# A change to a kernel

A Trainium2 kernel in raw Bass. Each change is traced through the code before it is run; then its result is given, and at the end why.

## The inputs

From the reference program:

~~~python
D_MODEL = 1024
BATCH = 1
SEQ = 256
DEPTH = 2
N_MIXERS = 2
N_HEADS = 16
HEAD_DIM = D_MODEL // N_HEADS
MOBA_BLOCK = 256
MOBA_TOPK = 3
Q_CHUNK = 32
ROPE_THETA = 10000.0
CONV_WIDTH = 3
D_FF = 2816
RMS_EPS = 1e-6
NEG_INF = -1e30
N_CONV_LAYERS = (DEPTH + 1) // 2
N_ATTN_LAYERS = DEPTH // 2
DEPTH_2 = 1
HEAD_DIM_2 = 64
Q_BLOCK = 128
EPS = 1e-6
NEG = -1e30
FORCE_SCORE = 1e4
SB_HEADS = 8
SB_W = SB_HEADS * HEAD_DIM_2
NSA_HEADS = 8
NSA_GROUPS = 2
NSA_HPG = NSA_HEADS // NSA_GROUPS
NSA_W = NSA_HEADS * HEAD_DIM_2
NSA_KV_W = NSA_GROUPS * HEAD_DIM_2
CMP_LEN = 32
CMP_STRIDE = 16
SEL_BLOCK = 64
SEL_TOPN = 4
WINDOW = 256
HGRN_HEADS = 4
HGRN_DK = 128
HGRN_DV = 128
HGRN_K_W = HGRN_HEADS * HGRN_DK
HGRN_V_W = HGRN_HEADS * HGRN_DV
HGRN_CHUNK = 64
N_BRANCH = 3
IN_SPLITS = (SB_W, SB_W, SB_W, NSA_W, 6 * NSA_KV_W, 3 * NSA_HEADS, HGRN_K_W, HGRN_K_W, HGRN_V_W, HGRN_V_W, N_BRANCH * D_MODEL)
IN_WIDTH = sum(IN_SPLITS)
PEER_HEADS = 8
PEER_NKEYS = 128
PEER_TOPK = 16
def setup_inputs(seed=0):
    out = dict(first_inputs(seed))
    for name, value in second_inputs(seed + 1).items():
        if name != "x":
            out[name + "_2"] = value
    return out
def setup_inputs(seed=0):
    import zlib
    import numpy as np
    out = dict(_drawn_inputs(seed))
    spreads = {}
    factors = {'ffn_norm': 3.174,
     'norm_mix_2': 6.92,
     'norm_ffn_2': 64.0,
     'nsa_cmp_pe_2': 31.928,
     'hgrn_norm_2': 24.224,
     'norm_final_2': 8.1}
    for name, (base, spread) in spreads.items():
        noise = np.random.default_rng([zlib.crc32(name.encode()), seed]).standard_normal(out[name].shape)
        drawn = base * np.exp(spread * noise) if base else spread * noise
        out[name] = jnp.asarray(drawn.astype(out[name].dtype))
    for name, factor in factors.items():
        out[name] = (out[name] * factor).astype(out[name].dtype)
    return out
~~~

## The kernel

This version passes the check below. Parts that the changes do not touch are left out, as marked.

~~~python
import numpy as np
import concourse.bass as bass
from concourse import mybir
F32 = mybir.dt.float32
F32R = mybir.dt.float32r
F16 = mybir.dt.float16
U32 = mybir.dt.uint32
ALU = mybir.AluOpType
ACT = mybir.ActivationFunctionType
AX = mybir.AxisListType
P = 128
T = 256
D = 1024
KD = D // P
FF = 2816
NF = FF // P
HD = 64
EPS = 1e-6
NEG = -1e30
SCALE = HD ** -0.5
RING = 3
LEVELS = [1 << l for l in range(8)]
NKEY = 128
TOPK = 16
PH = 8
CMP = 16
SC3 = 384
# ... lines 28 to 44 left out
class Step:
    def __init__(self, s, stride=0, i=None):
        self.s, self.stride, self.i = s, stride, i
    def lin(self, a, b=0):
        v = a * self.s + b
        return v if self.i is None else self.i * (a * self.stride) + v
    def mod(self, n, a=1, b=0):
        assert self.i is None or (a * self.stride) % n == 0
        return (a * self.s + b) % n
class Chain:
    def __init__(self, eng, sem):
        self.eng, self.sem, self.n, self.per, self.i = eng, sem, 0, 0, None
# ... lines 57 to 66 left out
def steps(eng, chain, lo, hi, body, fn, first=0, per=0):
    n = lo
    while n < min(first, hi):
        fn(Step(n))
        n += 1
    turns = (hi - n) // body
    if turns > 1:
        with eng.Fori(0, turns) as i:
            if chain is not None:
                at = chain.n
                chain.i, chain.per = i, per * body
            for u in range(body):
                fn(Step(n + u, body, i))
            if chain is not None:
                assert chain.n - at == per * body, (chain.n - at, per, body)
                chain.n = at + per * body * turns
                chain.i = None
        n += body * turns
    while n < hi:
        fn(Step(n))
        n += 1
def chunk_plan():
    at, out = 0, {}
# ... lines 90 to 96 left out
CH = chunk_plan()
UP0, DOWN0 = CH["peer"], CH["peer"] + NKEY
HALF = NKEY // 2
# ... lines 100 to 105 left out
def build(nc, stream, xT, par, con, alibi_t, wg, wcmpk, wcmpv, peT, subk, fin2, y):
    def sem(name):
        return nc.alloc_semaphore(name)
    def sb(name, shape, dt=F32):
        return nc.alloc_sbuf_tensor(name, shape, dt)
    base = (nc.sbuf_base + 63) // 64 * 64
# ... lines 112 to 129 left out
        def take(self, *dims, parts=P, dt=F32):
            o = self.at
            size = int(np.prod(dims)) // (2 if dt == F16 else 1)
            self.at += (size + 7) // 8 * 8
            assert self.at <= self.end, (self.at, self.end)
            return at(o, *dims, parts=parts, dt=dt)
    l_ = Area(0)
    raw = l_.take(RING, D)
    w_hi, w_lo = l_.take(RING, D, dt=F32R), l_.take(RING, D, dt=F32R)
    x = l_.take(KD, T)
    O_HH = l_.at
# ... lines 141 to 143 left out
    ones, eps, g_both, r_tok = l_.take(T), l_.take(1), l_.take(KD), l_.take(2)
    O_NORM = l_.at
# ... lines 146 to 149 left out
    def con_(name, n=None):
        o = COFF[name]
        return cons[:, o:o + (n or dict(CPARTS)[name])]
# ... lines 153 to 155 left out
    ps = nc.alloc_psum_tensor("ps", [P, 8, 512], F32)
    acc = ps[:, 0:4, :]
# ... lines 158 to 173 left out
    O_OT = m_.at
# ... lines 175 to 189 left out
    wk_s, wv_s = c_.take(16, HD), c_.take(16, HD)
    pe_s = c_.take(32, parts=HD)
# ... lines 192 to 194 left out
    st_s, st_l = at(O_OT, 8, SC3), at(O_OT + 8 * SC3, 8, SC3)
    assert O_OT + 16 * SC3 <= O_HF
    s_ = Area(SCR)
    alibi = s_.take(8, SC3)
# ... lines 199 to 205 left out
    h_o = g_.take(4, T)
# ... lines 207 to 213 left out
    emap = at(A0, NKEY, T)
    assert A0 + T * NKEY <= END
    t_ = Area(A0 + HALF * T, A0 + NKEY * T)
    O_TQ = t_.at
    t_q, t_s = t_.take(PH, T), t_.take(32, NKEY)
    t_1 = at(O_TQ, P // 2, TOPK, 2, dt=F16)
    t_b, t_if = t_.take(32, TOPK), t_.take(32, TOPK, 2, dt=F16)
    t_i = t_.take(32, TOPK).bitcast(U32)
    t_c = t_.take(16, TOPK * TOPK)
    t_g = t_.take(16, TOPK)
    t_w, t_wi, t_wj = (t_.take(16, TOPK).bitcast(U32) for _ in range(3))
# ... lines 225 to 231 stand in the diff
    gate_part = b_.take(2, T, dt=F16)
    iota_b = b_.take(P, 2, dt=F16)
    hot_b, hot_a = b_.take(GT // 2, P, 2, dt=F16), b_.take(2, GT // 2, HALF, 2, dt=F16)
    ez = [(z_hi, z_lo), (at(O_NORM, T, dt=F32R), at(O_NORM + T, T, dt=F32R))]
    y_out = at(O_HH, 2, D)
    fin_row = at(O_HH + 2 * D, D)
    y_sum, y_mean, y_r = (at(O_HH + 3 * D + 8 * i, 2) for i in range(3))
    s_x = sem("x_loaded")
    s_gain = sem("first_weights_loaded")
    s_par = sem("params_loaded")
    s_con = sem("constants_loaded")
# ... lines 243 to 249 stand in the diff
    s_ones = sem("ones_written")
    x_part = sem("x_part_updated")
    sq_part = sem("square_ready")
# ... lines 253 to 271 left out
    z_ready = sem("z_ready")
# ... lines 273 to 276 left out
    s_read = sem("scores_read")
# ... lines 278 to 290 left out
    hg_dve_s, hg_pe_s, hg_act_s = sem("hgrn_vector_stage"), sem("hgrn_tensor_stage"), sem("hgrn_scalar_stage")
# ... lines 292 to 296 left out
    tk_pe, tk_act, tk_dve = sem("topk_tensor_stage"), sem("topk_scalar_stage"), sem("topk_vector_stage")
# ... lines 298 to 300 left out
    tok_done, tok_sum, tok_scaled = sem("token_half_summed"), sem("token_square_sum"), sem("token_mean_square")
    tok_mean, tok_rms, y_normed = sem("token_mean_recip"), sem("token_rms_recip"), sem("y_part_normed")
    s_fin = sem("final_weight_loaded")
    NCH = CH["end"]
    ZB = {"sc": 0, "ffn0": KD, "ffn1": KD + NF, "merge": KD + 2 * NF, "peer": 2 * KD + 2 * NF}
# ... lines 306 to 320 left out
        steps(sp, None, 1, NCH, RING, one, first=4 * RING)
    def split_hi(act, st, a, b):
# ... lines 323 to 327 left out
        nc.scalar.activation(w_hi[:, r, :], raw[:, r, :], ACT.Copy).then_inc(hi_done, 1)
# ... lines 329 to 338 left out
    def walk_act(act, st, a, b):
        act.wait_ge(chunk_done, st.lin(a, b + 1))
# ... lines 341 to 347 left out
    def arrived(pe, st, a, b):
        r = st.mod(RING, a, b)
        pe.wait_ge(lo_done[r], lo_count(st, a, b))
        return r
    def exact(out, lhs, rhs, start, stop, **kw):
        nc.tensor.matmul(out, lhs[0], rhs[0], start=start, stop=False, **kw)
        nc.tensor.matmul(out, lhs[0], rhs[1], start=False, stop=False, **kw)
        return nc.tensor.matmul(out, lhs[1], rhs[0], start=False, stop=stop, **kw)
    def transposed(out, v, unit):
        return nc.tensor.transpose(out, v, unit)
    def wt(r, k):
        return w_hi[:, r, k * P:k * P + P], w_lo[:, r, k * P:k * P + P]
    def up(pe, slot, out, k0=0, nk=KD, rhs=(h_hi, h_lo), r0=0, inc=True, hwait=None):
        for k in range(nk):
            if hwait is not None and k % 2 == 0:
                pe.wait_ge(h_part, hwait + k // 2 + 1)
            ins = exact(out, wt(slot, k0 + k), (rhs[0][:, r0 + k, :], rhs[1][:, r0 + k, :]), k == 0, k == nk - 1)
        if inc:
            ins.then_inc(chunk_done, 1)
    def down(pe, slot, src, first, final):
        for o in range(KD):
            ins = exact(acc[:, o // 2, (o % 2) * T:(o % 2) * T + T], wt(slot, o), src, first and o % 2 == 0,
                        final, skip_group_check=True)
            if final and o % 2 and o < KD - 1:
                ins.then_inc(pair_done, 1)
        ins.then_inc(chunk_done, 1)
    def up_at(name, per, j, u):
# ... lines 375 to 413 stand in the diff
                nc.vector.scalar_tensor_tensor(y_out[:, c, f], acc_tok[:, c, f], y_r[:, c:c + 1], fin_row[:, f],
                                               ALU.mult, ALU.mult).then_inc(y_normed, 1)
    def keep_clock_pe(n, b, cols=T):
        for _ in range(n):
            nc.tensor.matmul(ps[:, b, 0:cols], ones[:, 0:P], ones[:, 0:cols], start=True, stop=True)
    def sums_pe(pe, i, k):
        pe.wait_ge(sq_part, 4 * i + k + 1)
        for j in (2 * k, 2 * k + 1):
            ins = nc.tensor.matmul(ps[:, 7, 0:T], ones[:, 0:P], sq[:, j, :], start=(j == 0), stop=(j == 7))
        if k == 3:
            ins.then_inc(sum_ready, 1)
    def first_pe(pe, i, slot, out, beside=True):
        hi_, lo_ = wide[i]
        for k in range(4):
# ... lines 428 to 430 left out
            for j in (2 * k, 2 * k + 1):
                ins = exact(out, wt(slot, j), (hi_[:, j, :], lo_[:, j, :]), j == 0, j == KD - 1)
        ins.then_inc(chunk_done, 1)
    def folded_pe(v, b):
        for j in range(2):
            ins = nc.tensor.matmul(ps[:, b, 0:T], ones[:, 0:P], v[:, j, :], start=j == 0, stop=j == 1)
        ins.then_inc(sum_ready, 1)
    def r_tok_pe(pe, n, row=rstd):
        pe.wait_ge(r_ready, n)
        for c in range(2):
            ins = nc.tensor.matmul(ps[:, 3, c:c + 1], row[:, c * P:c * P + P], ident[:, 0:1], start=c == 0, stop=c == 1,
                                   skip_group_check=True)
# ... lines 443 to 447 left out
    def gated_pe(pe, name, n, ups, body, free, free_base, i):
        def one(st):
            if st.s < n:
                if st.s >= 2:
                    pe.wait_ge(free, st.lin(1, free_base - 1))
                for u in range(ups):
                    slot = arrived(pe, st, *up_at(name, ups + 1, st.s, u))
# ... lines 455 to 463 left out
            if st.s >= 2:
                pe.wait_ge(z_ready, st.lin(1, ZB[name] - 1))
                r = arrived(pe, st, *down_at(name, ups + 1, n, st.s))
                down(pe, r, gz[st.mod(2)], st.s == 2, st.s == n + 1)
        steps(pe, None, 0, n, body, one, first=3)
# ... lines 469 to 482 left out
    def root_act(act, n):
        act.wait_ge(sum_ready, n + 1)
        nc.scalar.activation(norm_t[:, :], ps[:, 7, 0:T], ACT.Sqrt, bias=eps[:, 0:1], scale=1.0 / D).then_inc(rms_ready, 1)
# ... lines 486 to 546 left out
        both = cons[:, o:o + 2 * T].rearrange("p (a t) -> p a t", a=2)
# ... lines 548 to 550 left out
    def residual_add_dve(dve, stage, last, k):
        if k < 3:
            dve.wait_ge(pair_done, 3 * stage + k + 1)
        else:
            dve.wait_ge(chunk_done, last)
        nc.vector.tensor_tensor(x[:, 2 * k:2 * k + 2, :], x[:, 2 * k:2 * k + 2, :],
                                acc[:, k, :].rearrange("p (a t) -> p a t", a=2), ALU.add).then_inc(x_part, 1)
# ... lines 558 to 560 left out
    def split_pe(pe):
        g, c = TC["p_split"], CH["p_split"]
        for n in range(16):
# ... lines 564 to 570 left out
            ins.then_inc(chunk_done, 1)
# ... lines 572 to 580 left out
    def split_act(act):
# ... lines 582 to 588 left out
        for n in range(16):
            act.wait_ge(chunk_done, CH["p_split"] + n + 1)
# ... lines 591 to 597 left out
            if n == 8:
                act.wait_ge(square_scaled, 1)
                nc.scalar.activation(norm_t, conv_u, ACT.Sqrt, bias=eps[:, 0:1], scale=1.0 / D).then_inc(rms_ready, 1)
# ... lines 601 to 604 left out
    def split_dve(dve, dc):
        last = CH["p_split"]
        r4, r5, both = rstd, rope_a, rope_b
# ... lines 608 to 663 left out
    def split_z(dve, dc, st, name, per, n, last=False):
        hi_, lo_ = gz[st.mod(2)]
        dve.wait_ge(z_full, st.lin(1, ZB[name] + 1))
        if st.s >= 2:
            a, b = down_at(name, per, n, st.s)
            dve.wait_ge(chunk_done, st.lin(a, b + 1))
        dc.link(nc.vector.tensor_copy(hi_, z_f))
        nc.vector.tensor_tensor(lo_, z_f, hi_.bitcast(F32), ALU.subtract).then_inc(z_ready, 1)
# ... lines 672 to 681 left out
    def ffn_dve(dve, dc, name, wname, sems0):
        n = NF
        def one(st, last=False):
# ... lines 685 to 688 left out
            dve.wait_ge(chunk_done, st.lin(a, b + 1))
            if st.s >= 1:
                dve.wait_ge(z_ready, st.lin(1, ZB[name]))
# ... lines 692 to 721 left out
        steps(act, None, 0, NF, 2, one, first=2)
        walk_act(act, Step(NF), *down_at(name, 3, NF, NF))
    def sc_dve(dve, dc):
        def one(st, last=False):
            par = st.mod(2)
            for u in range(3):
# ... lines 728 to 732 left out
                if u == (2 if st.s == 0 else 1):
                    dve.wait_ge(c_copied, st.lin(1, 1))
                    if st.s >= 1:
                        dve.wait_ge(z_ready, st.lin(1))
                    dc.mark(nc.vector.tensor_tensor(rope_b, silu_o, rope_a, ALU.mult))
                    dc.link(nc.vector.tensor_tensor(copied[:, 0, :], bank(par, 0), rstd[:, :], ALU.mult))
            dve.wait_ge(chunk_done, st.lin(a, b + 1))
# ... lines 740 to 746 left out
    def sc_act(act):
        def one(st):
            for u in range(2):
                walk_act(act, st, *up_at("sc", 4, st.s, u))
            if st.s >= 1:
                act.wait_ge(z_ready, st.lin(1))
            nc.scalar.activation(silu_o, bank(st.mod(2), 1), ACT.Copy).then_inc(c_copied, 1)
# ... lines 754 to 771 left out
    def tokens_pe(pe, name, n, src, skip=0):
        g = TC[name] + skip
        for i in range(n // 2):
            pe.wait_ge(tile_copied, g - 1 + i if i < 2 else g - 2 + 2 * i)
            for u in range(2):
# ... lines 777 to 783 left out
                ins.then_inc(chunk_done, 1)
    def tokens_act(act, name, n, skip=0, scale=lambda c: 1.0):
        for i in range(n // 2):
            for u in range(2):
                act.wait_ge(chunk_done, CH[name] + skip + 2 * i + u + 1)
# ... lines 789 to 793 left out
    def copy_heads(act, n):
        src = bank(n % 2, 0)
# ... lines 796 to 808 left out
    def query_act(act):
        for n in range(KD):
            act.wait_ge(chunk_done, CH["pq"] + n + 1)
            nc.scalar.activation(t_q[:, n, :], bank(n % 2, 0), ACT.Copy).then_inc(tile_copied, 1)
# ... lines 813 to 835 left out
    def qk_pe(pe):
# ... lines 837 to 842 left out
        def one(st):
            if st.s >= 2:
                pe.wait_ge(tile_copied, st.lin(1, -1))
            slot = arrived(pe, st, 1, CH["qkv"])
# ... lines 847 to 854 left out
        steps(pe, None, 0, 16, 6, one, first=4)
        swap(Step(16))
        r_tok_pe(pe, 1)
    def qk_act(act):
        def one(st):
            act.wait_ge(chunk_done, st.lin(1, CH["qkv"] + 1))
            if st.s >= 2:
                act.wait_ge(rope_done, st.lin(1, -1))
            nc.scalar.activation(copied[:, st.mod(2), :], bank(st.mod(2), 0), ACT.Copy).then_inc(tile_copied, 1)
            split_hi(act, st, 1, CH["qkv"] + RING)
        steps(act, None, 0, 16, 6, one, first=4)
# ... lines 866 to 875 left out
        steps(dve, dc, 0, 16, 6, one, first=4, per=2)
    def prev(st, n=1):
        return Step(st.s - n, st.stride, st.i)
    def score_bank(base, j):
        return (4, 5, 2, 3)[j % 4] if base == HB["moba"] else 4 + j % 2
    def head_stages_pe(pe, base, q, k, v):
        tb = TB[base]
        def scores(j):
            read = base + j - (2 if base == HB["moba"] else 0)
            if read > 0:
                pe.wait_ge(s_read, read)
# ... lines 887 to 900 left out
        def values(j):
# ... lines 902 to 907 left out
            nc.tensor.matmul(ps[:, p, HD:2 * HD], a_t[:, p, 2 * P:SC3], v(j, 1), start=False,
# ... lines 909 to 921 left out
    def half_of(j):
        return slice(j % 2 * HD, j % 2 * HD + HD)
    def copy_weights(act, base, st):
        act.wait_ge(et_ready, st.lin(1, TB[base] + 1))
        if base + st.s >= 2:
            act.wait_ge(pv_ready, st.lin(1, base - 1))
        nc.scalar.activation(a_t[:, st.mod(2), :], ps[:, 6 + st.mod(2), 0:SC3], ACT.Copy).then_inc(et_copied, 1)
# ... lines 929 to 934 stand in the diff
                    act.wait_ge(et_ready, st.lin(1, TB[base] - 1))
                for c, (lo, hi) in enumerate(((0, P), (P, SC3))):
                    ins = nc.scalar.activation(a_e[:, p, lo:hi], a_s[:, p, lo:hi], ACT.Exp,
# ... lines 938 to 945 stand in the diff
        one(Step(n))
        one(Step(n + 1))
    def soft_dve(dve, dc, base, n, bias, out, loop=True, beside=None):
        def score(st):
            p = st.mod(2)
# ... lines 951 to 953 left out
            for c, (lo, hi) in enumerate(((0, P), (P, SC3))):
                ins = nc.vector.tensor_tensor_reduce(a_s[:, p, lo:hi], ps[:, score_bank(base, st.s), lo:hi],
                                                     bias(st)[:, lo:hi], -SCALE,
                                                     3e38, ALU.add, ALU.min, a_max[:, p, c:c + 1])
            ins.then_inc(s_read, 1)
        def rows(st):
# ... lines 960 to 963 left out
            out(st, ps[:, st.mod(2), 0:2 * HD].rearrange("p (c d) -> p c d", c=2)).then_inc(o_read, 1)
        def one(st):
            if st.s < n:
                score(st)
            if st.s >= 3:
                rows(prev(st, 3))
            if beside is not None:
                beside(dve, st.s)
        steps(dve, dc, 0, n, 2, one, first=4 if loop else n, per=1)
# ... lines 973 to 978 left out
    def gate_pe(pe, g, lo=0, hi=KD):
        if lo == 0 and g >= 2 and g != 5:
            pe.wait_ge(gate_raw, 4 if g == 7 else g - 1)
        r = arrived(pe, Step(g), 1, CH["gm"])
        for k in range(lo, hi):
            ins = exact(ps[:, gate_bank(g), 0:T], wt(r, k), (h_hi[:, k, :], h_lo[:, k, :]), k == 0, k == KD - 1)
        if hi == KD:
            ins.then_inc(chunk_done, 1)
    def gate_act(act, g):
        act.wait_ge(chunk_done, CH["gm"] + g + 1)
        nc.scalar.activation(gate_tile(g), ps[:, gate_bank(g), 0:T], ACT.Copy).then_inc(gate_raw, 1)
        split_hi(act, Step(g), 1, CH["gm"] + RING)
    def gate_dve(dve, g):
# ... lines 992 to 1002 stand in the diff
            if j >= 2:
                pe.wait_ge(logit_ready, j - 1)
            b, l = 6 + j % 2, st_l[:, j, :]
            nc.tensor.matmul(ps[:, b, 0:SC3], con_("behind"), l, start=True, stop=False, skip_group_check=True)
            nc.tensor.matmul(ps[:, b, P:T], ones[:, 0:P], l[:, T:SC3], start=False, stop=True, skip_group_check=True)\
                .then_inc(soft_summed, 1)
        def values(j):
# ... lines 1010 to 1015 left out
            nc.tensor.matmul(ps[:, b, HD:2 * HD], a[:, T:SC3], v(st, 1), start=False, stop=True).then_inc(pv_ready, 1)
# ... lines 1017 to 1041 left out
    def stick_act(act, ac, base, n):
        def soft(st):
            l = st_l[:, st.lin(1), :]
            act.wait_ge(s_read, st.lin(1, base + 1))
# ... lines 1046 to 1054 left out
        for j in range(n):
            soft(Step(j))
            if j in (1, 3, 5):
                gate_act(act, j // 2)
# ... lines 1059 to 1061 left out
        gate_act(act, 3)
        gate_act(act, 4)
        for j in range(n):
            weight(Step(j))
            if j % 4 == 3:
                gate_act(act, 5 + j // 4)
        act.wait_ge(hg_dve_s, 1)
        nc.scalar.activation(h_k, h_tmp, ACT.Exp).then_inc(hg_act_s, 1)
        act.wait_ge(hg_act_s, 3)
        gate_act(act, 7)
# ... lines 1072 to 1078 stand in the diff
            l = st_l[:, j, :]
            nc.vector.scalar_tensor_tensor(l, st_s[:, j, :], 0.0, l, ALU.max, ALU.add).then_inc(soft_whole, 1)
        def logit(j):
            dve.wait_ge(soft_summed, j + 1)
            nc.vector.tensor_tensor(st_l[:, j, :], st_s[:, j, :], ps[:, 6 + j % 2, 0:SC3], ALU.subtract)\
                .then_inc(logit_ready, 1)
        def rows(st):
            dve.wait_ge(pv_ready, st.lin(1, base + 1))
            out(st, ps[:, st.mod(2), 0:2 * HD].rearrange("p (c d) -> p c d", c=2)).then_inc(o_read, 1)
# ... lines 1088 to 1091 left out
        dve.wait_ge(s_read, base + n)
# ... lines 1093 to 1100 left out
        for j in range(n):
            rows(Step(j))
            if j % 4 == 3:
                gate_dve(dve, 6 + j // 4)
    def head_cols(st, o=0):
        return otok[:, :, bass.ds(st.lin(HD, o), HD)]
    def rows_soft(st, o):
        dst = head_cols(st)
# ... lines 1109 to 1142 left out
    def feat_pe(pe, lo, hi):
        for n in range(lo, hi):
            pe.wait_ge(tile_copied, TC["p_feat"] + n - 1)
            up(pe, arrived(pe, Step(n), 1, CH["p_feat"]), ps[:, n % 2, 0:T])
    def feat_act(act, lo, hi):
        for n in range(lo, hi):
            act.wait_ge(chunk_done, CH["p_feat"] + n + 1)
            nc.scalar.activation(hfeat[:, n, :], ps[:, n % 2, 0:T], ACT.Copy).then_inc(tile_copied, 1)
            split_hi(act, Step(n), 1, CH["p_feat"] + RING)
    def feat_dve(dve, lo, hi):
        for n in range(lo, hi):
            walk_dve(dve, Step(n), 1, CH["p_feat"])
# ... lines 1155 to 1161 stand in the diff
            for half in range(2):
                ins = nc.vector.tensor_tensor(
                    dst[half * HD:half * HD + HD, :, :, 0:15], src[:, :, :, half:half + 15],
                    pe_s[:, 16 * half:16 * half + 16].unsqueeze(2).unsqueeze(3).broadcast_to([HD, 16, 2, 15]), ALU.add)
        ins.then_inc(cmp_dve_s, 1)
    def cmp_dve(dve, dc):
        feat_dve(dve, 0, 4)
        dve.wait_ge(cmp_pe_s, 2)
        nc.vector.scalar_tensor_tensor(ce, ps[:, 2, 0:256], SCALE, con_("cmpbias"), ALU.mult, ALU.add)\
# ... lines 1171 to 1184 left out
        dc.link(nc.vector.tensor_tensor(cm2, cm2, con_("rowok").unsqueeze(1).broadcast_to([P, 8, 2]), ALU.mult))
# ... lines 1186 to 1189 left out
        for b in range(2):
            src = ps[:, 2 + b, :].rearrange("p (h c d) -> p h c d", h=4, c=2)
            for c in range(2):
                ins = nc.vector.tensor_copy(
                    otok[:, c, 512 + b * 256:512 + b * 256 + 256].rearrange("p (h d) -> p h d", h=4), src[:, :, c, :])
# ... lines 1195 to 1199 left out
        nc.vector.tensor_tensor(h_tmp, h_lf, hf, ALU.subtract).then_inc(hg_dve_s, 1)
# ... lines 1201 to 1204 left out
        feat_dve(dve, 12, 16)
    def cmp_pe(pe):
        pe.wait_ge(gate_copied, 1)
# ... lines 1208 to 1214 stand in the diff
                             start=(l == 0), stop=(l == 15))
        for l in range(16):
            ins = nc.tensor.matmul(ps[0:HD, 3, 0:HD], blk_v[:, l, :, :].rearrange("p g c -> p (g c)"), wv_s[:, l, :],
# ... lines 1218 to 1268 left out
    def rows_nsa(dc):
        def out(st, o):
            h, branch = st.s // 2, 2 - st.s % 2
            gh = gates.rearrange("p c (h b) -> p b h c", b=3)[:, branch, h, :]
            dst = otok[:, :, 512 + h * HD:512 + h * HD + HD]
# ... lines 1274 to 1280 left out
    def halves(v, lv, a=None):
# ... lines 1282 to 1284 left out
    def compact(v, lv):
        return v.rearrange("p (m u) -> p m u", u=LEVELS[lv])
    o_acc = ps[:, 0:2, :].rearrange("p a t -> p (a t)").rearrange("p (a t) -> p a t", a=4)
    def hg_act(act):
        for lv, L in enumerate(LEVELS):
# ... lines 1290 to 1298 left out
            if lv == 0:
                gate_act(act, 12)
# ... lines 1301 to 1304 left out
            gate_act(act, 13 + lv)
        gate_act(act, 21)
        act.wait_ge(lv_added, len(LEVELS))
        nc.scalar.activation(h_tmp, o_acc, ACT.Square).then_inc(hg_act_s, 1)
        gate_act(act, 22)
# ... lines 1310 to 1318 stand in the diff
            walk_act(act, Step(e), 1, CH["br"])
    def hg_pool(pool):
        def values(lv):
# ... lines 1322 to 1328 left out
        for lv in range(2, len(LEVELS)):
            values(lv)
    def hg_dve(dve, dc):
        def widen(lv):
            dve.wait_ge(lv_exp, lv)
            for_c, for_r = halves(h_c, lv - 1), halves(h_r, lv - 1)
            L = LEVELS[lv - 1]
# ... lines 1336 to 1340 left out
        def decay(lv):
            p = lv % 2
            dve.wait_ge(lv_exp, lv + 1)
            q, k = compact(lv_q[:, p, :], lv), compact(lv_k[:, p, :], lv)
            nc.vector.tensor_tensor(q, q, halves(hq, lv)[1], ALU.mult)
            nc.vector.tensor_tensor(k, k, halves(h_k, lv)[0], ALU.mult).then_inc(lv_ready, 1)
        def mask(lv):
# ... lines 1348 to 1351 left out
            src = ps[:, 2 + p, :].rearrange("p (a t) -> p a t", a=4)
            if lv < len(LEVELS) - 1:
                m = con_("pairs")[:, lv * P - P:lv * P] if lv else ident
                m = m.unsqueeze(1).broadcast_to([P, 4, P])
                ins = nc.vector.tensor_tensor(lv_a[:, p], src, m, ALU.mult)
            else:
                ins = nc.vector.tensor_copy(lv_a[:, p], src)
            ins.then_inc(lv_masked, 1)
# ... lines 1360 to 1372 stand in the diff
            gate_dve(dve, 12 + lv)
        gate_dve(dve, 21)
        gate_dve(dve, 22)
        dve.wait_ge(lv_added, len(LEVELS))
        dc.link(nc.vector.tensor_tensor(h_o, o_acc, hg, ALU.mult))
        gate_dve(dve, 23)
        dve.wait_ge(hg_act_s, 6)
        dc.link(nc.vector.tensor_tensor(h_o, h_o, h_tmp, ALU.mult))
        dc.link(nc.vector.tensor_copy(oT_hi[:, 8:12, :], h_o))
        nc.vector.tensor_tensor(oT_lo[:, 8:12, :], h_o, oT_hi[:, 8:12, :].bitcast(F32), ALU.subtract)\
            .then_inc(hg_dve_s, 1)
# ... lines 1384 to 1387 left out
    def hg_pe(pe):
        pe.wait_ge(o_read, HB["end"])
        pe.wait_ge(ot_split, 8)
# ... lines 1391 to 1397 stand in the diff
            pe.wait_ge(lv_masked, lv + 1)
            pe.wait_ge(lv_copied, lv + 1)
            for a in range(4):
                ins = nc.tensor.matmul(halves(o_acc, lv, a)[1], lv_i[:, p, a * P:a * P + P],
                                       compact(lv_a[:, p, a, :], lv), start=False, stop=lv == len(LEVELS) - 1,
                                       skip_group_check=True)
            ins.then_inc(lv_added, 1)
        for lv in range(len(LEVELS)):
            p = lv % 2
            if lv >= 2:
                pe.wait_ge(lv_copied, lv - 1)
            pe.wait_ge(lv_values, lv + 1)
# ... lines 1410 to 1417 stand in the diff
                pe.wait_ge(lv_masked, lv - 1)
            else:
                pe.wait_ge(gate_raw, 13 + lv)
            for a in range(4):
                ins = nc.tensor.matmul(ps[:, 2 + p, a * P:a * P + P], lv_k[:, p, a * P:a * P + P],
                                       lv_q[:, p, a * P:a * P + P], start=True, stop=True)
# ... lines 1424 to 1429 stand in the diff
            else:
                added(lv - 1)
        gate_pe(pe, 22)
        added(len(LEVELS) - 1)
# ... lines 1434 to 1436 left out
        for b in range(2):
            ins = nc.tensor.matmul(ps[:, 2 + b, :], ones[:, 0:P], tmp2[:, b * 512:b * 512 + 512], start=True, stop=True)
# ... lines 1439 to 1442 left out
    def merge_pe(pe):
        for e, (i, m) in enumerate(BR):
            if i == 3:
                pe.wait_ge(z_ready, ZB["merge"] + m + 1)
                down(pe, arrived(pe, Step(e), 1, CH["br"]), ez[m % 2], m == 0, m == KD - 1)
# ... lines 1448 to 1453 left out
            if i == 2:
                pe.wait_ge(hg_dve_s, 4)
# ... lines 1456 to 1461 left out
    def branch_dve(dve, dc, e):
        i, m = BR[e]
        b = BRANCHES.index(e)
        z, src = sg0[:, 2 * m:2 * m + 2, :], ps[:, branch_bank(e), :].rearrange("p (a t) -> p a t", a=2)
        dve.wait_ge(chunk_done, CH["br"] + e + 1)
        dve.wait_ge(sg_ready, i + 1)
        if i == 0:
            nc.vector.tensor_tensor(z, z, src, ALU.mult).then_inc(branch_taken, 1)
            return
        g = sg12[:, (i - 1) * KD + 2 * m:(i - 1) * KD + 2 * m + 2, :]
        nc.vector.tensor_tensor(part, g, src, ALU.mult).then_inc(branch_taken, 1)
        dve.wait_ge(branch_taken, b + 1)
        dc.link(nc.vector.tensor_tensor(z, z, part, ALU.add))
    def merged_dve(dve, dc, j):
        hi_, lo_ = ez[j % 2]
        dc.link(nc.vector.tensor_copy(hi_, sg0[:, j, :]))
        nc.vector.tensor_tensor(lo_, sg0[:, j, :], hi_.bitcast(F32), ALU.subtract).then_inc(z_ready, 1)
    def merge_dve(dve, dc):
        for e, (i, m) in enumerate(BR):
# ... lines 1481 to 1485 left out
            if i == 3 and m + 2 < KD:
                dve.wait_ge(chunk_done, CH["br"] + e + 1)
# ... lines 1488 to 1490 left out
    def peer_turn_pe(pe):
# ... lines 1492 to 1495 left out
        ins.then_inc(tk_pe, 1)
    def peer_scores_pe(pe):
        pe.wait_ge(tile_copied, TC["pq"] + KD)
# ... lines 1499 to 1509 stand in the diff
            nc.scalar.activation(t_s[:, 4 * b:4 * b + 4, :], ps[:, b, :].rearrange("p (r k) -> p r k", r=4),
                                 ACT.Copy, scale=r_tok[:, b // 4:b // 4 + 1]).then_inc(tk_act, 1)
    def top16(dc, rows, src, best, where, us):
        for lo in range(0, rows, 8):
            rs = range(lo, min(lo + 8, rows))
            for at0 in (0, 8):
                for r in rs:
                    dc.mark(nc.vector.max(best[:, r, at0:at0 + 8], src[:, r, :]))
                    yield us
                dc.need()
                for r in rs:
                    dc.mark(nc.vector.max_index(where[:, r, at0:at0 + 8], best[:, r, at0:at0 + 8], src[:, r, :]))
                    yield us
                dc.need()
                for r in rs if at0 == 0 else ():
                    dc.mark(nc.vector.match_replace(src[:, r, :], best[:, r, 0:8], src[:, r, :], -3e38))
                    yield us
                dc.need()
    def peer_top(dve, dc):
        dve.wait_ge(tk_act, 8)
        yield from top16(dc, 32, t_s, t_b, t_i, 0.22)
        dc.mark(nc.vector.tensor_copy(t_16, con_("iota16").unsqueeze(2).broadcast_to([P, TOPK, 2])))
# ... lines 1532 to 1592 left out
    def take_gates(dve, half, st):
        dve.wait_ge(gm_done, st.lin(1, NB * half + 1))
        v = emap_of(half, st)
        nc.vector.scalar_tensor_tensor(v, ps[:, 6 + st.mod(2), :].rearrange("p (t a) -> p a t", t=GT), 1.0 / GSCALE, v, ALU.mult, ALU.mult)\
            .then_inc(gm_taken, 1)
    def gates_of_batch_pe(pe, half, st):
# ... lines 1599 to 1601 left out
        for q in range(GT):
            out = ps[:, 6 + st.mod(2), q * HALF:q * HALF + HALF]
# ... lines 1604 to 1607 left out
    def expert_up_pe(pe, st, a, b):
        if a * st.s + b >= 2:
            pe.wait_ge(gelu_done, st.lin(a, b - 1))
        up(pe, arrived(pe, st, a, b + UP0), ps[:, 4 + st.mod(2, a, b), 0:T],
           hwait=HP[6] if a * st.s + b == 0 else None)
    def expert_down_pe(pe, st, a, b):
        n = a * st.s + b
# ... lines 1615 to 1621 stand in the diff
        peer_turn_pe(pe)
        def second(st):
            for u in range(2):
                expert_up_pe(pe, st, 2, HALF + u)
            gates_of_batch_pe(pe, 0, st)
        steps(pe, None, 0, NB, 6, second, first=2)
        def third(st):
            for u in range(2):
                expert_down_pe(pe, st, 2, u)
            gates_of_batch_pe(pe, 1, st)
        steps(pe, None, 0, NB - 1, 6, third, first=2)
# ... lines 1633 to 1640 stand in the diff
            nc.scalar.activation(emap[:, st.lin(1), :], ps[:, 4 + st.mod(2), 0:T], ACT.Gelu).then_inc(gelu_done, 1)
            split_hi(act, st, 1, UP0 + RING)
        steps(act, None, 0, 48, 6, one)
        act.wait_ge(tk_dve, 1)
        nc.scalar.activation(t_g, t_g, ACT.Exp).then_inc(tk_act, 1)
        steps(act, None, 48, HALF, 6, one)
        act.wait_ge(tk_pe, 9)
        nc.scalar.activation(iota_b, con_("iota").unsqueeze(2).broadcast_to([P, P, 2]), ACT.Copy)
        nc.scalar.activation(idx, ps[:, 0:2, 0:T], ACT.Copy)
        nc.scalar.activation(gate_full, ps[:, 2, 0:T], ACT.Copy, scale=GSCALE).then_inc(tk_act, 1)
        steps(act, None, HALF, NKEY, 6, one)
        def z(st, gates=None):
            if st.s >= 2:
                act.wait_ge(chunk_done, st.lin(1, DOWN0 - 1))
            if gates is not None:
                act.wait_ge(gm_taken, gates)
            nc.scalar.activation(ez[st.mod(2)][0], emap[:, st.lin(1), :], ACT.Copy).then_inc(ez_hi, 1)
            if st.s >= 2:
                split_hi(act, st, 1, DOWN0 - 2 + RING)
        z(Step(0), NB)
        steps(act, None, 1, HALF, 6, z, first=2)
        z(Step(HALF), 2 * NB)
        steps(act, None, HALF + 1, NKEY - RING, 6, z)
        for n in range(NKEY - RING, NKEY):
            z(Step(n))
    def peer_dve(dve, dc):
# ... lines 1667 to 1682 left out
        steps(dve, dc, 0, NB, 6, second, first=1, per=2)
        walk_dve(dve, Step(NKEY - 1), 1, UP0)
        take_gates(dve, 0, Step(NB - 1))
        def z_rest(st, a, b):
            p = st.mod(2, a, b)
            dve.wait_ge(ez_hi, st.lin(a, b + 1))
            nc.vector.tensor_tensor(ez[p][1], emap[:, st.lin(a, b), :], ez[p][0].bitcast(F32), ALU.subtract)\
                .then_inc(z_ready, 1)
        z_rest(Step(0), 1, 0)
        def third(st, last=False):
# ... lines 1693 to 1701 left out
        steps(dve, dc, 0, NB - 1, 6, third, first=1, per=2)
        third(Step(NB - 1), last=True)
        take_gates(dve, 1, Step(NB - 1))
        def fourth(st):
            z_rest(st, 1, 0)
            walk_dve(dve, st, 1, DOWN0 - 2)
        steps(dve, None, HALF, NKEY - RING, 6, fourth)
        for n in range(NKEY - RING, NKEY):
            fourth(Step(n))
    HP = {5: 0, 6: 4}
    with nc.Block() as block:
# ... lines 1713 to 1721 left out
            sp.wait_ge(s_y, 16 * 4)
        @block.gpsimd
        def _(pool):
# ... lines 1725 to 1741 stand in the diff
        def _(pe):
            pe.wait_ge(s_ones, 2)
            keep_clock_pe(8, 5)
            gated_pe(pe, "sc", KD, 3, 6, z_full, 0, 0)
            gated_pe(pe, "ffn0", NF, 2, 2, up_scaled, 0, 1)
# ... lines 1747 to 1757 left out
            gated_pe(pe, "ffn1", NF, 2, 2, up_scaled, NF, 3)
# ... lines 1759 to 1840 left out
def constants():
# ... lines 1842 to 1871 left out
    alibi = np.stack([np.where(k <= t, -s * (t - k), NEG) / SCALE for s in slopes], 1).astype(np.float32)
# ... lines 1873 to 1966 left out
~~~

## The check

Each version is built for the chip and then run in the instruction-level simulator with its race detector on. The run must end, and the outputs must be finite and agree with the reference within bounds. A version can fail by a data race, a semaphore race, a deadlock, NaN or inf, wrong values, a read of memory that it has not written, or a refusal by the build. The simulator fills memory that was never written with NaN and refuses most reads of bytes that still belong to an earlier tile. The race detector takes semaphore waits and drains, with what follows from them, as order. Queue order serves between TensorE's matmuls and transposes, except in the row-tile case below; on another engine it does not order a compute instruction's write after an earlier compute instruction's read, whatever the distance. It also counts as data races, when nothing orders them, two engines on one PSUM bank and 32-partition quadrant, reads included; two matmuls from different row tiles of one tiling mode into one bank and quadrant; and two Pool instructions in which different Q7 cores both read or both write the same 16 partitions, the cores being counted from each operand's start partition. A wait on an engine's compute instruction covers its earlier compute instructions. Most reads of SBUF or PSUM bytes last written under another tensor's name are refused, padding included.

## Change 1, to the kernel above

~~~diff
--- before.py
+++ after.py
@@ -225,7 +225,7 @@
     t_wf, t_16 = t_.take(2, 16, TOPK, dt=F16), t_.take(TOPK, 2, dt=F16)
     t_m = t_.take(16, 1)
     t_key = t_.take(3, 2, P)
-    keys_s = t_.take(2 * NKEY)
+    keys_s = t_.take(NKEY)
     b_ = Area(O_CONS + COFF["swap"], O_CONS + COFF["rowok"])
     idx = b_.take(2, T, dt=F16)
     gate_full = b_.take(T)
@@ -243,7 +243,6 @@
     s_small = sem("gate_weights_loaded")
     s_cmp = sem("compression_loaded")
     s_keys = sem("sub_keys_loaded")
-    keys_zeroed = sem("sub_keys_zeroed")
     ring_full = [sem(f"ring_full{r}") for r in range(RING)]
     chunk_done = sem("chunk_multiplied")
     pair_done = sem("last_down_pair_summed")
@@ -375,39 +374,49 @@
         return per, CH[name] + u - min(j, 2)
     def down_at(name, per, n, j):
         return per, CH[name] + (per - 3 if j < n else -2 if j == n else -per - 1)
+    def last_downs_pe(pe):
+        n = NKEY - 2
+        slots = {}
+        for c in range(2):
+            for u in range(2):
+                if c == 0:
+                    pe.wait_ge(z_ready, ZB["peer"] + n + u + 1)
+                    slots[u] = arrived(pe, Step(n + u), 1, DOWN0)
+                z = [v[:, c * P:c * P + P] for v in ez[u]]
+                for lhs, rhs, last in ((z[0], w_hi, False), (z[0], w_lo, False), (z[1], w_hi, u == 1)):
+                    for h in range(2):
+                        ins = nc.tensor.matmul(acc[:, 2 * c + h, :], lhs, rhs[:, slots[u], h * 512:h * 512 + 512],
+                                               start=False, stop=last, skip_group_check=True)
+            ins.then_inc(tok_done, 1)
     def x_tokens_pe(pe):
         for c in range(2):
             for k in range(KD):
                 nc.tensor.matmul(acc[:, 2 * c + k // 4, k % 4 * P:k % 4 * P + P], x[:, k, c * P:c * P + P], ident,
                                  start=k % 4 == 0, stop=False, skip_group_check=True)
-    def down_tokens(pe, slot, src, final):
+    def down_tokens(pe, slot, src):
         for c in range(2):
             z = [v[:, c * P:c * P + P] for v in src]
-            for lhs, rhs, last in ((z[0], w_hi, False), (z[0], w_lo, False), (z[1], w_hi, final)):
+            for lhs, rhs in ((z[0], w_hi), (z[0], w_lo), (z[1], w_hi)):
                 for h in range(2):
                     ins = nc.tensor.matmul(acc[:, 2 * c + h, :], lhs, rhs[:, slot, h * 512:h * 512 + 512],
-                                           start=False, stop=last, skip_group_check=True)
-            if final:
-                ins.then_inc(tok_done, 1)
-        if not final:
-            ins.then_inc(chunk_done, 1)
+                                           start=False, stop=False, skip_group_check=True)
+        ins.then_inc(chunk_done, 1)
     def final_act(act):
+        nc.scalar.activation(y_r[:, 0:1], eps[:, 0:1], ACT.Sqrt)
         for c in range(2):
             act.wait_ge(tok_done, c + 1)
             nc.scalar.activation(y_out[:, c, :], acc_tok[:, c, :], ACT.Square, accum_out=y_sum[:, c:c + 1])\
                 .then_inc(tok_sum, 1)
-        for c in range(2):
             act.wait_ge(tok_mean, c + 1)
             nc.scalar.activation(y_r[:, c:c + 1], y_mean[:, c:c + 1], ACT.Sqrt).then_inc(tok_rms, 1)
     def final_dve(dve):
+        dve.wait_ge(s_fin, 16)
         for c in range(2):
             dve.wait_ge(tok_sum, c + 1)
             nc.vector.tensor_scalar(y_sum[:, c:c + 1], y_sum[:, c:c + 1], 1.0 / D, EPS, ALU.mult, ALU.add)\
                 .then_inc(tok_scaled, 1)
             dve.wait_ge(tok_scaled, c + 1)
             nc.vector.reciprocal(y_mean[:, c:c + 1], y_sum[:, c:c + 1]).then_inc(tok_mean, 1)
-        dve.wait_ge(s_fin, 16)
-        for c in range(2):
             dve.wait_ge(tok_rms, c + 1)
             for h in range(2):
                 f = slice(h * 512, h * 512 + 512)
@@ -929,6 +938,8 @@
     def soft_act(act, base, n, loop=True, beside=None):
         def one(st):
             p = st.mod(2)
+            if st.s >= 2:
+                copy_weights(act, base, prev(st, 2))
             if st.s < n:
                 act.wait_ge(s_read, st.lin(1, base + 1))
                 if TB[base] + st.s >= 2:
@@ -938,8 +949,6 @@
                                                bias=a_max[:, p, c:c + 1], scale=-1.0,
                                                accum_out=a_sum[:, st.lin(1, base), c:c + 1])
                 ins.then_inc(e_ready, 1)
-            if st.s >= 2:
-                copy_weights(act, base, prev(st, 2))
             if beside is not None:
                 beside(act, st.s)
         steps(act, None, 0, n, 2, one, first=2 if loop else n)
@@ -992,11 +1001,11 @@
         walk_dve(dve, Step(g), 1, CH["gm"])
     def stick_pe(pe, base, n, q, k, v):
         def scores(j):
-            pe.wait_ge(s_read, base + j)
+            pe.wait_ge(s_read, base + max(j - 2, 0))
             for s in (j, j + 1):
-                nc.tensor.matmul(ps[:, 4 + s % 2, 0:T], k(s)[:, 0:P], q(s), start=True, stop=True)
+                nc.tensor.matmul(ps[:, 4 + s % 4, 0:T], k(s)[:, 0:P], q(s), start=True, stop=True)
             for s in (j, j + 1):
-                nc.tensor.matmul(ps[:, 4 + s % 2, T:SC3], k(s)[:, P:T], q(s)[:, P:T], start=True, stop=True)\
+                nc.tensor.matmul(ps[:, 4 + s % 4, T:SC3], k(s)[:, P:T], q(s)[:, P:T], start=True, stop=True)\
                     .then_inc(s_ready, 1)
         def sums_behind(j):
             pe.wait_ge(soft_whole, j + 1)
@@ -1072,7 +1081,7 @@
     def stick_dve(dve, dc, base, n, out):
         def mask(st):
             dve.wait_ge(s_ready, st.lin(1, base + 1))
-            nc.vector.scalar_tensor_tensor(st_s[:, st.lin(1), :], ps[:, 4 + st.mod(2), 0:SC3], SCALE, con_("strict"),
+            nc.vector.scalar_tensor_tensor(st_s[:, st.lin(1), :], ps[:, 4 + st.mod(4), 0:SC3], SCALE, con_("strict"),
                                            ALU.mult, ALU.add).then_inc(s_read, 1)
         def whole(j):
             dve.wait_ge(soft_ready, j + 1)
@@ -1155,7 +1164,7 @@
     def cmp_blocks_dve(dve, dc):
         dc.mark(nc.vector.memset(blk_k, 0.0))
         dc.link(nc.vector.memset(blk_v, 0.0))
-        dve.wait_ge(s_cmp, 16 * 4)
+        dve.wait_ge(s_cmp, 16 * 7)
         dve.wait_ge(heads_scaled, NWIDE // 4)
         for dst, hd in ((blk_k, 24), (blk_v, 26)):
             src = heads[0:HD, hd:hd + 2, :].rearrange("p g (c l) -> p l g c", l=16)
@@ -1208,7 +1217,7 @@
         pe.wait_ge(heads_scaled, NWIDE // 4)
         pe.wait_ge(h_part, HP[5] + 4)
         feat_pe(pe, 0, 2)
-        pe.wait_ge(s_cmp, 16 * 4)
+        pe.wait_ge(s_cmp, 16 * 7)
         pe.wait_ge(cmp_dve_s, 1)
         for l in range(16):
             nc.tensor.matmul(ps[0:HD, 2, 0:32], wk_s[:, l, :], blk_k[:, l, :, :].rearrange("p g c -> p (g c)"),
@@ -1310,9 +1319,9 @@
         act.wait_ge(hg_pe_s, 2)
         nc.scalar.activation(h_tmp.rearrange("p a t -> p (a t)"), ps[:, 2:4, :].rearrange("p a t -> p (a t)"), ACT.Ln,
                              bias=eps[:, 0:1], scale=1.0 / P).then_inc(hg_act_s, 1)
+        gate_act(act, 23)
         act.wait_ge(hg_act_s, 5)
         nc.scalar.activation(h_tmp, h_tmp, ACT.Exp, scale=-0.5).then_inc(hg_act_s, 1)
-        gate_act(act, 23)
         act.wait_ge(gate_raw, 3 * KD)
         for e, v in enumerate((sg0, sg12[:, 0:KD, :], sg12[:, KD:2 * KD, :])):
             nc.scalar.activation(v, v, ACT.Sigmoid).then_inc(sg_ready, 1)
@@ -1360,13 +1369,14 @@
         dve.wait_ge(hg_dve_s, 1)
         dve.wait_ge(hg_act_s, 3)
         nc.vector.tensor_tensor(h_o, hq, h_k, ALU.mult).then_inc(hg_dve_s, 1)
+        decay(0)
         dve.wait_ge(hg_pe_s, 1)
-        nc.vector.tensor_tensor(h_o.rearrange("p a t -> p (a t)"), ps[:, 6:8, :].rearrange("p a t -> p (a t)"),
+        nc.vector.tensor_tensor(h_o.rearrange("p a t -> p (a t)"), ps[:, 0:2, :].rearrange("p a t -> p (a t)"),
                                 hi.rearrange("p a t -> p (a t)"), ALU.mult).then_inc(hg_dve_s, 1)
         for lv in range(len(LEVELS) + 1):
             if lv + 1 < len(LEVELS):
                 widen(lv + 1)
-            if lv < len(LEVELS):
+            if 0 < lv < len(LEVELS):
                 decay(lv)
             if lv >= 1:
                 mask(lv - 1)
@@ -1391,7 +1401,7 @@
         pe.wait_ge(hg_dve_s, 2)
         o2 = h_o.rearrange("p a t -> p (a t)")
         for b in range(2):
-            ins = nc.tensor.matmul(ps[:, 6 + b, :], ones[:, 0:P], o2[:, b * 512:b * 512 + 512], start=True, stop=True)
+            ins = nc.tensor.matmul(ps[:, b, :], ones[:, 0:P], o2[:, b * 512:b * 512 + 512], start=True, stop=True)
         ins.then_inc(hg_pe_s, 1)
         def added(lv):
             p, L = lv % 2, LEVELS[lv]
@@ -1410,8 +1420,6 @@
             for a in range(4):
                 ins = transposed(ps[:, 4 + p, a * P:a * P + P], lv_v[:, p, a * P:a * P + P], ident)
             ins.then_inc(lv_turned, 1)
-            if lv == 0:
-                pe.wait_ge(hg_dve_s, 3)
             gate_pe(pe, 14 + lv, 0, KD // 2)
             pe.wait_ge(lv_ready, lv + 1)
             if lv >= 2:
@@ -1424,6 +1432,7 @@
             ins.then_inc(lv_scored, 1)
             gate_pe(pe, 14 + lv, KD // 2, KD)
             if lv == 0:
+                pe.wait_ge(hg_dve_s, 3)
                 for b in range(2):
                     nc.tensor.matmul(ps[:, b, :], ident, o2[:, b * 512:b * 512 + 512], start=True, stop=False,
                                      skip_group_check=True)
@@ -1499,11 +1508,16 @@
         pe.wait_ge(rtok_copied, 3)
         pe.wait_ge(s_keys, 32)
         for c in range(2):
-            for a in range(PH):
-                ins = nc.tensor.matmul(ps[:, 4 * c + a // 2, (a % 2) * T:(a % 2) * T + T], t_q[:, a, c * P:c * P + P],
-                                       keys_s, start=True, stop=True)
-                if a % 2:
-                    ins.then_inc(tk_pe, 1)
+            for a0 in (0, 4):
+                for turned in range(2):
+                    for i in range(4):
+                        a, h = a0 + i % 2 * 2 + i // 2, (i + turned) % 2
+                        rows = slice(h * HD, h * HD + HD)
+                        o = (a % 2) * T + h * NKEY
+                        ins = nc.tensor.matmul(ps[:, 4 * c + a // 2, o:o + NKEY], t_q[rows, a, c * P:c * P + P],
+                                               keys_s[rows, :], start=True, stop=True)
+                        if turned and i >= 2:
+                            ins.then_inc(tk_pe, 1)
     def peer_top_act(act):
         for b in range(8):
             act.wait_ge(tk_pe, b + 1)
@@ -1615,7 +1629,7 @@
         if n == 0:
             x_tokens_pe(pe)
         pe.wait_ge(z_ready, st.lin(a, b + ZB["peer"] + 1))
-        down_tokens(pe, arrived(pe, st, a, b + DOWN0), ez[st.mod(2, a, b)], n == NKEY - 1)
+        down_tokens(pe, arrived(pe, st, a, b + DOWN0), ez[st.mod(2, a, b)])
     def peer_pe(pe):
         pe.wait_ge(tk_act, 8)
         steps(pe, None, 0, HALF, 6, lambda st: expert_up_pe(pe, st, 1, 0), first=2)
@@ -1633,8 +1647,8 @@
         expert_down_pe(pe, Step(HALF - 2), 1, 0)
         gates_of_batch_pe(pe, 1, Step(NB - 1))
         expert_down_pe(pe, Step(HALF - 1), 1, 0)
-        steps(pe, None, HALF, NKEY - 1, 6, lambda st: expert_down_pe(pe, st, 1, 0))
-        expert_down_pe(pe, Step(NKEY - 1), 1, 0)
+        steps(pe, None, HALF, NKEY - 2, 6, lambda st: expert_down_pe(pe, st, 1, 0))
+        last_downs_pe(pe)
     def peer_act(act):
         def one(st):
             act.wait_ge(chunk_done, st.lin(1, UP0 + 1))
@@ -1725,17 +1739,14 @@
             nc.gpsimd.memset(eps, EPS).then_inc(s_ones, 1)
             nc.gpsimd.memset(ones[:, :], 1.0).then_inc(s_ones, 1)
             pool.dma_start(wg_s, wg).then_inc(s_small, 16)
-            pool.wait_ge(chunk_done, CH["ffn1"] + NF)
-            pool.dma_start(wk_s, wcmpk).then_inc(s_cmp, 16)
-            pool.dma_start(wv_s, wcmpv).then_inc(s_cmp, 16)
-            pool.dma_start(pe_s, peT).then_inc(s_cmp, 16)
-            pool.dma_start(alibi, alibi_t).then_inc(s_cmp, 16)
+            for i, (dst, src) in enumerate([(wk_s, wcmpk), (wv_s, wcmpv), (pe_s, peT)] +
+                                           [(alibi[:, 2 * k:2 * k + 2, :], alibi_t[:, 2 * k:2 * k + 2, :]) for k in range(4)]):
+                pool.wait_ge(chunk_done, CH["ffn1"] + 7 * i + 7)
+                pool.dma_start(dst, src).then_inc(s_cmp, 16)
             hg_pool(pool)
             pool.wait_ge(chunk_done, CH["pq"])
-            nc.gpsimd.memset(keys_s, 0.0).then_inc(keys_zeroed, 1)
-            pool.wait_ge(keys_zeroed, 1)
-            pool.dma_start(keys_s[0:HD, 0:NKEY], subk[0, :, :]).then_inc(s_keys, 16)
-            pool.dma_start(keys_s[HD:P, NKEY:2 * NKEY], subk[1, :, :]).then_inc(s_keys, 16)
+            for h in range(2):
+                pool.dma_start(keys_s[h * HD:h * HD + HD, :], subk[h, :, :]).then_inc(s_keys, 16)
             pool.wait_ge(chunk_done, DOWN0)
             pool.dma_start(fin_row, fin2).then_inc(s_fin, 16)
         @block.tensor
~~~

### Trace

1. Hunks, in order.
 - `keys_s` shrinks from 2*NKEY to NKEY columns; semaphore `keys_zeroed` goes.
 - New `last_downs_pe` merges experts 126 and 127 (`ez`, ring slots, PSUM banks 0-3, `tok_done`); `down_tokens` loses `final`.
 - `final_act`/`final_dve` interleave the halves and add a Sqrt into `y_r`; `s_fin` is waited for first.
 - `soft_act`: `copy_weights` moves before the Exp.
 - Stick scores use banks 4-7 instead of 4-5; `mask` follows.
 - `s_cmp` waits go from 64 to 112; Pool issues seven paced DMAs.
 - `gate_act(23)` precedes the last Exp of `hg_act`.
 - `hg_dve`: `decay(0)` goes earlier; the HGRN sum moves from banks 6-7 to 0-1; the `hg_dve_s` 3 wait moves.
 - `peer_scores_pe`: eight K=64 matmuls per four-head group replace four K=128 ones.
 - `peer_pe` ends with `steps(HALF, NKEY - 2)` and `last_downs_pe`. Pool drops the memset.

2. `last_downs_pe`. Does a wait need the `chunk_done` increments of experts 126 and 127? `z` for n=127 waits `DOWN0+126`, met by expert 125. `fourth(127)` goes through `walk_dve(..., DOWN0-2)`, which concerns chunk `DOWN0+125`. The printed waits need nothing later. `steps(64,126,6)` gives 10 turns, then 124 and 125. `ez[u]` is right because 126 is even. `tok_done` rises after both u for c=0 (banks 0,1), then for c=1 (banks 2,3); `stop` falls on u=1. The order of values and the waits hold.

3. Final stage. Is the extra `activation(y_r[:, 0:1], eps[:, 0:1], ACT.Sqrt)` loose? `y_r` lies in the old `h_hi`/`h_lo` space. Act has by then passed `chunk_done >= DOWN0+126` in `z(127)`, so every up matmul has read `h`. The real write of `y_r[:,0]` comes after `tok_mean` 1, which follows `tok_sum` 1, an increment by a later Act instruction; that orders the two writes. DVE reads after `tok_rms` c+1. Act squares banks 2,3 while DVE reads banks 0,1. No cycle: `tok_done`, `tok_sum`, `tok_scaled`, `tok_mean`, `tok_rms` run forward per half. `fin_row` is waited for at 16 as before.

4. `soft_act`. Can the earlier `copy_weights` for head s-2 block? It waits `et_ready` for s-2; the Exp of s already waited for `TB-1+s`, the same head. Its other wait is `pv_ready` through s-4, which depends on `et_copied` of s-4, given two trips earlier. The added dependence points backwards only.

5. Stick banks. Scores j=0 write banks 4,5; j=2 write 6,7 with wait `base+0`; j=4 reuse 4,5 at `base+2`, that is after masks 0 and 1; j=6 waits `base+4`, so banks 6,7 are read. `mask` reads `4 + st.mod(4)`, the same bank. The row half of s has the parity of s wherever `half_of` applies, so each bank keeps one row tile. `sums_behind` later writes banks 6,7 after `soft_whole`; the printed `dve.wait_ge(s_read, base + n)` is on the queue that leads there, though the calls of `mask` and the PE order are left out. Whether `mask` runs inside a runtime loop is also left out, and is not guessed.

6. Compression DMAs. i=6 waits for `ffn1+49`, below the 66 chunks of ffn1; both printed waits ask for 7*16=112, the full sum, so no partial count is met. Whether `wk_s` is free from `ffn1+7` on depends on left-out layout lines.

7. HGRN. `decay(0)` waits `lv_exp` 1 and only reads `hq` and `h_k`. The sum matmuls write banks 0,1 after `o_read` HB["end"]; DVE reads them and raises `hg_dve_s` to 3; PE waits for 3 before `ident @ o2` writes banks 0,1 and reads `h_o`. Gate 14 no longer waits for 3, and the sum is out of banks 6-7, so the removed wait has nothing left there to guard. `gate_act(23)` needs chunk gm+24; `gate_dve(23)` likewise stands ahead of the `hg_act_s` 6 wait. The PE placement of gate 23 is left out.

8. Peer scores, data first. Rows 0-63 of `keys_s` hold one key table and rows 64-127 the other, both from DMA; `s_keys` 32 is waited for. `t_q[rows]` against `keys_s[rows, :]` gives columns h*128 onward, equal to the old block-diagonal product. `start=True` clears bits, not data. `tk_pe` rises at turned=1, i=2 (bank 0) and i=3 (bank 1), so 8 in all, in bank order as `peer_top_act` needs.

9. Peer scores, banks and row tiles, c=0, a0=0, with a = i%2*2 + i//2:
 - turned 0: (a0,h0,bank 0), (a2,h1,bank 1), (a1,h0,bank 0), (a3,h1,bank 1).
 - turned 1: (a0,h1,bank 0), (a2,h0,bank 1), (a1,h1,bank 0), (a3,h0,bank 1).
 With K=64, h=0 is the row tile at partition 0 and h=1 the one at 64. Each output covers all 128 partitions, hence all four quadrants. Bank 0 is thus written by row tile 0 at turned 0, i=2 and by row tile 64 at turned 1, i=0. Does anything order them? No wait stands between the two rounds; the only PE waits are above the loop, and `tk_pe` is for Act. Only i=3 lies between, in tile 64 and bank 1; it is in one row tile with its successor, but its relation to i=2 is again across row tiles. The Trainium skill's PSUM page says that different row tiles may not access one bank at the same time and that software must synchronise them. Its TensorE page does record matmuls finishing in program order, which could spare the numbers, yet the check excludes queue order across row tiles. The columns are disjoint, but the rule is by bank and quadrant. The same crossing recurs for bank 1, for a0=4, and for c=1.

10. Forecast. The straight-line pair in step 9 is present on every schedule and nothing printed orders it. The other hunks close or rest on unseen lines. The expected failure is a row-tile bank race in the peer scores; what could spare it is the alternation, which keeps the two crossing matmuls from being adjacent.

Verdict before the run: it fails with a data race (chance of passing: 35 in 100).

### Result

The version failed with a data race.

~~~text
PsumBankConflict: PSUM bank conflict (core 0): PE WRITE(ps) and the earlier PE WRITE(ps) both use PSUM bank 0, partitions 0-31, and nothing orders them: the earlier instruction is PE instruction #7485 and engine PE is only synchronized with PE instructions through #7482. PSUM collision: two Tensor Engine matmuls from different row tiles (stationary operands at SBUF partitions 0 and 64, tiling mode 64x128) write the same PSUM bank quadrant (partitions 0-127 and 0-127) without ordering. The PE array runs different row tiles of one tiling mode concurrently; on trn2 this is NRT error 1004 (PSUM_COLLISION) at 4 or more fp32 columns per matmul and silently wrong sums at 1-2 columns.
Prior Instruction I-6038 :  PE Matmult out=[dt.float32@ps_set+256:[[4096, 128], [1, 128]]] in=[dt.float32@m50104_89_138_set:[[128, 64], [1, 128]], dt.float32@m36248_74_123_set+256:[[2048, 64], [1, 128]]] start_tensor_calc=True stop_tensor_calc=True tile_size=(64, 128) tile_position=(0, 0) 
Current Instruction I-6040 :  PE Matmult out=[dt.float32@ps_set+128:[[4096, 128], [1, 128]]] in=[dt.float32@m50104_89_138_set+8192:[[128, 64], [1, 128]], dt.float32@m36248_74_123_set+131072:[[2048, 64], [1, 128]]] start_tensor_calc=True stop_tensor_calc=True tile_size=(64, 128) tile_position=(64, 0) 
~~~

## Trying a fix

Step 9 found this: #7485 (I-6038) is `turned` 0, `i` 2, tile 0, columns 256-383; I-6040 is `turned` 1, `i` 0, tile 64, columns 128-255; both use bank 0. Giving each `h` its own bank keeps the K=64 pairs without a wait; the Act copy must restore row order.

~~~diff
--- before.py
+++ after.py
@@ -1510,17 +1510,17 @@
         for c in range(2):
             for a0 in (0, 4):
-                for turned in range(2):
-                    for i in range(4):
-                        a, h = a0 + i % 2 * 2 + i // 2, (i + turned) % 2
-                        rows = slice(h * HD, h * HD + HD)
-                        o = (a % 2) * T + h * NKEY
-                        ins = nc.tensor.matmul(ps[:, 4 * c + a // 2, o:o + NKEY], t_q[rows, a, c * P:c * P + P],
-                                               keys_s[rows, :], start=True, stop=True)
-                        if turned and i >= 2:
-                            ins.then_inc(tk_pe, 1)
+                for i in range(8):
+                    a, h = a0 + i // 2, i % 2
+                    rows = slice(h * HD, h * HD + HD)
+                    o = (i // 2) * NKEY
+                    ins = nc.tensor.matmul(ps[:, 4 * c + a0 // 2 + h, o:o + NKEY], t_q[rows, a, c * P:c * P + P],
+                                           keys_s[rows, :], start=True, stop=True)
+                    if i >= 6:
+                        ins.then_inc(tk_pe, 1)
     def peer_top_act(act):
         for b in range(8):
             act.wait_ge(tk_pe, b + 1)
-            nc.scalar.activation(t_s[:, 4 * b:4 * b + 4, :], ps[:, b, :].rearrange("p (r k) -> p r k", r=4),
+            dst = t_s[:, 8 * (b // 2):8 * (b // 2) + 8, :].rearrange("p (a h) k -> p h a k", h=2)[:, b % 2, :, :]
+            nc.scalar.activation(dst, ps[:, b, :].rearrange("p (r k) -> p r k", r=4),
                                  ACT.Copy, scale=r_tok[:, b // 4:b // 4 + 1]).then_inc(tk_act, 1)
     def top16(dc, rows, src, best, where, us):
~~~

Even banks now take only row tile 0 and odd banks only row tile 64. Each bank receives four 128-column blocks, its last at `i` 6 or 7, so `tk_pe` still rises eight times in bank order. Score (c, a, h) still reaches `t_s` row 16c + 2a + h, and `r_tok` still goes by `b // 4`. The new risks are the stepped Act output and a fault in the final stage that the first stop hid. Chance of passing: 84 in 100.

The patched version passed the check.

The run confirms that even banks for row tile 0 and odd banks for row tile 64 end the conflict, and that the stepped `t_s` write keeps the scores right; the patched version was not run on a chip. It cures the fault without a wait and keeps the K=64 pairs and the halved `keys_s`, giving up only the `turned` order. No other printed place needs this mend. The other hunks passed together with it; no run tested one alone.

## Why change 1 failed

The deciding rule stands in the check and on the PSUM page of the Trainium skill: different row tiles of one tiling mode may not write one bank and quadrant unordered, disjoint columns or not.

Before the change the operands were full height, `t_q[:, a, ...]` against the zero-padded `keys_s`, so there was one row tile and queue order served.

On a chip, harm comes where the matmuls overlap: the PSUM page measured error 1004 at four or more columns, and these have 128. This sequence was not run on one.

The trace in hindsight. Step 9 decided it: its order of banks and tiles matches the run, with one matmul between the two that cross. The alternation that step 10 thought might spare the version did not.

Step 7 says `decay(0)` "only reads `hq` and `h_k`", which is false: it also writes `lv_q[:, 0]` and `lv_k[:, 0]` in place and raises `lv_ready`.

Recounted and right: 10 turns then 124 and 125, `DOWN0+126`, 49 below 66, 112, and eight `tk_pe` increments.

Step 3 placed `y_r` in the old `h_hi`/`h_lo` space by a guess, since those lines are left out. Steps 5, 6 and 7 also leaned on left-out lines and said so. The patched version keeps all the other hunks, so the check found no fault in them there. Whether completion order would spare the numbers, as step 9 allows, was not tested.

To carry over. When a full-height matmul is split into row halves, list for each PSUM bank which row tiles write it. Two row tiles of one tiling mode that write one bank and quadrant with nothing but queue order between them are a race in this check, whatever their columns, and here the one matmul issued between did not order them.
